# A change to a kernel

A Trainium2 kernel in Tile for eight cores. Each change is traced through the code before it is run; then its result is given, and at the end why.

## The inputs

From the reference program:

~~~python
D_MODEL = 1024
BATCH = 1
SEQ = 1024
DEPTH = 1
SSM_GROUP = 16
SSM_WIDTH = D_MODEL // 2
SSM_GROUPS = SSM_WIDTH // SSM_GROUP
SSM_STATE = 64
CONV_WIDTH = D_MODEL
CONV_K = 3
D_FF = 4 * D_MODEL
NORM_EPS = 1e-6
DT_MIN = 1e-3
DT_MAX = 1e-1
SPLIT_SIZES = (SSM_WIDTH, CONV_WIDTH, CONV_WIDTH, CONV_WIDTH, D_MODEL, D_MODEL)
IN_COLS = sum(SPLIT_SIZES)
SPLIT_POINTS = tuple(int(v) for v in np.cumsum(SPLIT_SIZES)[:-1])
kernel_name = "hybrid_s5_shortconv_gated_block"
~~~

The reference program's inputs, by name, type and shape, before any split over the cores:

~~~text
x: bfloat16 [1, 1024, 1024]
norm_mix_g: bfloat16 [1, 1024]
w_in: bfloat16 [1, 1024, 5632]
b_in: bfloat16 [1, 5632]
lam_re: bfloat16 [1, 32, 64]
lam_im: bfloat16 [1, 32, 64]
log_dt: bfloat16 [1, 32]
ssm_b_re: bfloat16 [1, 32, 64, 16]
ssm_b_im: bfloat16 [1, 32, 64, 16]
ssm_c_re: bfloat16 [1, 32, 16, 64]
ssm_c_im: bfloat16 [1, 32, 16, 64]
ssm_d: bfloat16 [1, 512]
w_glu_a: bfloat16 [1, 512, 1024]
w_glu_b: bfloat16 [1, 512, 1024]
conv_w: bfloat16 [1, 3, 1024]
conv_b: bfloat16 [1, 1024]
w_conv_out: bfloat16 [1, 1024, 1024]
w_out: bfloat16 [1, 1024, 1024]
norm_mlp_g: bfloat16 [1, 1024]
w_ff1: bfloat16 [1, 1024, 4096]
w_ff2: bfloat16 [1, 4096, 1024]
norm_final_g: bfloat16 [1024]
~~~

## The kernel

This version passes the check below. Parts that the changes do not touch are left out, as marked.

~~~python
import contextlib
import concourse.bass as bass
import concourse.tile as tile
from concourse import mybir
from concourse.libnrt import (
    PhysicalAddress,
    get_dma_mask_from_physical,
    logical_to_physical_core_id,
)
from concourse.masks import make_identity
BF = mybir.dt.bfloat16
F32 = mybir.dt.float32
AF = mybir.ActivationFunctionType
OP = mybir.AluOpType
POOL = mybir.EngineType.Pool
ORDERED = {mybir.EngineType.SP, mybir.EngineType.PE, mybir.EngineType.Activation, mybir.EngineType.DVE, POOL}
EPS = 1e-6
MAGIC = 12582912.0
TWO_PI = 6.283185307179586
KEEP = {
    "x_own", "cols", "g_fin", "w_ga", "w_gb", "w_co", "w_o", "w_f1", "x_tl", "pairs", "z_mine", "z_all",
    "c_mine", "c_all", "g_mine0", "g_mine1", "g_all0", "g_all1", "xg", "ident", "sqrt_eps", "colt",
}
def input_shard_spec():
    every = ("core_a", "core_b", "hbm")
    return {
        "lam_re": (None, every, None),
        "lam_im": (None, every, None),
        "log_dt": (None, every),
        "ssm_b_re": (None, every, None, None),
        "ssm_b_im": (None, every, None, None),
        "ssm_c_re": (None, every, None, None),
        "ssm_c_im": (None, every, None, None),
        "ssm_d": (None, every),
        "conv_w": (None, None, every),
        "conv_b": (None, every),
        "w_ff1": (None, None, "hbm"),
        "w_ff2": (None, "hbm", None),
    }
def _peer(arm, rank):
    lg = arm.logical - arm.logical % 8 + rank
    phys = logical_to_physical_core_id(lg, arm.node_id_4, trn_type="TRN2")
    pa = PhysicalAddress.from_phys(phys)
    return pa, get_dma_mask_from_physical(arm.pa.phys, phys)
def kernel(tc: tile.TileContext, ins: dict, outs: list) -> None:
    nc = tc.nc
    out = outs[0]
    v, s, g, te, sy = nc.vector, nc.scalar, nc.gpsimd, nc.tensor, nc.sync
    pid = sy.partition_id()
    pid_g = g.partition_id()
    with (
        tc.tile_pool(name="sb", bufs=1) as sb,
        tc.tile_pool(name="ps", bufs=1, space=bass.MemoryType.PSUM) as pp,
        contextlib.ExitStack() as early_stack,
    ):
        early = early_stack.enter_context(tc.tile_pool(name="early", bufs=1))
        def T(name, shape, dt=BF):
            return (sb if name in KEEP else early).tile(shape, dt, name=name)
        def PS(tag, shape, dt, bufs):
            return pp.tile(shape, dt, name=tag, tag=tag, bufs=bufs)
        fl = lambda t: t[:].rearrange("p a b c -> p (a b c)")
        f3 = lambda t: t.rearrange("p a b -> p (a b)")
        small = lambda name: T(name, [128, 4], F32)
        w_in = T("w_in", [128, 8, 704])
        rows = T("rows", [16, 128])
        rowt = T("rowt", [21, 128])
        u_bias = T("u_bias", [128, 64])
        ldt = T("ldt", [128, 4])
        cnat = T("cnat", [64, 2, 2, 64])
        ynat = T("ynat", [128, 2, 4, 16])
        x_own = T("x_own", [128, 1, 1024])
        x_tl = T("x_tl", [128, 4, 256])
        g_fin = T("g_fin", [128, 256])
        w_ga = T("w_ga", [128, 4, 1024])
        w_gb = T("w_gb", [128, 4, 1024])
        w_co = T("w_co", [128, 8, 1024])
        w_o = T("w_o", [128, 8, 1024])
        w_f1 = T("w_f1", [128, 8, 2048])
        z_mine = T("z_mine", [128, 4, 128])
        z_all = T("z_all", [128, 4, 128])
        c_mine = T("c_mine", [128, 8, 128])
        c_all = T("c_all", [128, 8, 128])
        g_mine = [T("g_mine%d" % i, [128, 8, 128]) for i in range(2)]
        g_all = [T("g_all%d" % i, [128, 8, 128]) for i in range(2)]
        cols = T("cols", [128, 16], F32)
        colt = T("colt", [128, 21], F32)
        g_mix = lambda k: cols[:, k : k + 1]
        lam_re, lam_im = cols[:, 8:12], cols[:, 12:16]
        tcol = lambda i: colt[:, i : i + 1]
        xT_own = [T("xT_own%d" % i, [128, 2, 128]) for i in range(4)]
        xT = [T("xT%d" % i, [128, 8, 2, 128]) for i in range(4)]
        xg = T("xg", [128, 8, 128])
        diag = T("diag", [128, 128])
        ssq = T("ssq", [128, 2], F32)
        rstd = T("rstd", [128, 1], F32)
        warm = T("warm", [128, 512])
        ident = T("ident", [128, 128])
        pw_exp = T("pw_exp", [128, 4], F32)
        preload = T("preload", [128, 1], F32)
        pairs = T("pairs", [128, 128], F32)
        sqrt_eps = T("sqrt_eps", [128, 1], F32)
        V0, V1, V2, V3, V4, V5, V6, V7, NK = 0, 9, 18, 26, 34, 42, 50, 51, 52
        kv = T("kv", [128, NK], F32)
# ... lines 104 to 107 left out
        zwin = T("zwin", [128, 4, 240])
        vbuf = T("vbuf", [128, 10, 128])
        skip = T("skip", [128, 4, 128])
        W2PI = 6.28317
        order = contextlib.ExitStack()
        order.enter_context(tc.manual_schedule(engines=ORDERED))
        xsrc = ins["x"][0].rearrange("(c t) d -> c t d", t=8)
        wsrc = ins["w_in"][0].rearrange("(k p) f -> p k f", p=128)
        def load_lam(e, i, nm):
            e.dma_start(
                out=rows[8 + 4 * i : 12 + 4 * i, :].rearrange("g (h n) -> g h n", h=2),
                in_=ins[nm][0].unsqueeze(1).to_broadcast([4, 2, 64]),
            )
        load_lam(s, 0, "lam_re")
        load_lam(s, 1, "lam_im")
        s.dma_start(out=rows[0:8, :], in_=ins["norm_mix_g"][0].rearrange("(k p) -> k p", p=128))
        s.dma_start(out=ldt[:], in_=ins["log_dt"][0].partition_broadcast(128))
        sy.dma_start(out=x_own[:], in_=xsrc[:, bass.ds(pid, 1), :])
        def load_w(i, base):
            sy.dma_start(
                out=w_in[:, :, 64 + 128 * i : 192 + 128 * i],
                in_=wsrc[:, :, bass.ds(pid * 128 + base, 128)],
            )
        sy.dma_start(out=w_in[:, :, 0:64], in_=wsrc[:, :, bass.ds(pid * 64, 64)])
        load_w(1, 1536)
        load_w(2, 2560)
        for i, cn in enumerate(("ssm_c_re", "ssm_c_im")):
            sy.dma_start(
                out=cnat[:, i, :, :],
                in_=ins[cn][0].rearrange("g c n -> (g c) n").unsqueeze(1).to_broadcast([64, 2, 64]),
            )
        def load_b(e, i, bn):
            for h in range(2):
                e.dma_start(out=ynat[64 * h : 64 * h + 64, i, :, :], in_=ins[bn][0].rearrange("g n c -> n g c"))
        load_b(sy, 0, "ssm_b_re")
        sy.dma_start(out=rowt[0:8, :], in_=ins["norm_mlp_g"][0].rearrange("(k p) -> k p", p=128))
        sy.dma_start(out=rowt[13:16, :], in_=ins["conv_w"][0])
        sy.dma_start(out=rowt[16:17, :], in_=ins["conv_b"][:, :])
        def load_rowt():
            g.dma_start(
                out=rowt[17:21, :].rearrange("g (t a) -> g t a", t=8),
                in_=ins["ssm_d"][0].rearrange("(g a) -> g a", a=16).unsqueeze(1).to_broadcast([4, 8, 16]),
            )
            g.dma_start(out=u_bias[:], in_=ins["b_in"][0, bass.ds(pid_g * 64, 64)].partition_broadcast(128))
        def load_rowt2():
            g.dma_start(
                out=rowt[11:13, :],
                in_=ins["b_in"][0, 3584:5632].rearrange("(r i p) -> i r p", i=2, p=128)[:, bass.ds(pid_g, 1), :],
            )
            g.dma_start(
                out=rowt[8:11, :],
                in_=ins["b_in"][0, 512:3584].rearrange("(i r p) -> i r p", i=3, p=128)[:, bass.ds(pid_g, 1), :],
            )
        def load_tail():
            for n in range(4):
                a = slice(256 * n, 256 * n + 256)
                g.dma_start(
                    out=x_tl[32 * n : 32 * n + 32, :, :],
                    in_=xsrc[:, bass.ds(pid_g, 1), a].rearrange("(b q) o d -> q b (o d)", b=4),
                )
                g.dma_start(out=g_fin[32 * n : 32 * n + 32, :], in_=ins["norm_final_g"][a].partition_broadcast(32))
        def touch(t):
            g.memset(t, 0.0)
        def load_late_w_in():
            touch(w_in[0:1, 0, 64:65])
            load_w(0, 512)
            sy.dma_start(out=w_in[:, :, 448:704], in_=wsrc[:, :, bass.ds(pid * 256 + 3584, 256)])
        def load_glu():
            for dst, name in ((w_gb, "w_glu_b"), (w_ga, "w_glu_a")):
                src = ins[name][0].rearrange("(r g a) d -> g r a d", r=8, g=4)
                for gi in range(4):
                    sy.dma_start(out=dst[:, gi, :], in_=src[gi])
        def load_k8(dst, name, gate):
            src = ins[name][0].rearrange("(k p) d -> p k d", p=128)
            for k in range(8):
                if gate:
                    touch(dst[0:1, k, 0:1])
                sy.dma_start(out=dst[:, k, :], in_=src[:, k, :])
        f1src = ins["w_ff1"][0].rearrange("(k p) f -> p k f", p=128)
        def load_f1(n, gate):
            for i in range(n[0], n[1]):
                h, k = divmod(i, 8)
                a = slice(1024 * h, 1024 * h + 1024)
                if gate:
                    g.memset(w_f1[0:1, k, a.start : a.start + 1], 0.0)
                sy.dma_start(out=w_f1[:, k, a], in_=f1src[:, k, a])
        def xTh(half, k):
            return xT[k % 4][:, 4 * half : 4 * half + 4, k // 4, :]
        def project(half, col):
            ps = PS("mm", [128, 512], F32, 5)
            for k in range(8):
                te.matmul(ps[:], w_in[:, k, col : col + 128], xTh(half, k), start=k == 0, stop=k == 7)
            return ps
        p4 = lambda ps: ps[:].rearrange("p (t c) -> p t c", t=4)
        def gate(ps, half, i):
            s.activation(g_mine[i][:, 4 * half : 4 * half + 4, :], p4(ps), AF.Sigmoid, bias=tcol(11 + i))
        cg = T("cg", [128, 8, 128])
        cb_ = T("cbg", [128, 8, 128])
        halves = [slice(0, 4), slice(4, 8)]
        def conv_gate(half, ps):
            s.activation(cg[:, halves[half], :], p4(ps), AF.Identity, bias=tcol(9))
        def conv_value(half, ps):
            v.scalar_tensor_tensor(out=vbuf[:, 2 + 4 * half : 6 + 4 * half, :], in0=p4(ps), scalar=tcol(10), in1=cg[:, halves[half], :], op0=OP.add, op1=OP.mult)
        def conv_out_gate(half):
            ps = project(half, 64)
            s.activation(cb_[:, halves[half], :], p4(ps), AF.Identity, bias=tcol(8))
        dt_t, lrdt, theta, turns = small("dt_t"), small("lrdt"), small("theta"), small("turns")
# ... lines 215 to 218 left out
        ex = T("ex", [128, 4, NK], F32)
# ... lines 220 to 232 left out
        C1, C2 = 6.28125, 0.0019350051879882812
        C3 = TWO_PI - C1 - C2
        pair_of = lambda t: t.unsqueeze(2).to_broadcast([128, 4, 2])
        per_col = lambda t: t[:].unsqueeze(2).to_broadcast([128, 4, NK])
        per_group = lambda t: t[:].unsqueeze(1).to_broadcast([128, 4, NK])
        def ts(o, i, a, op0, b=None, op1=None):
            if op1 is None:
                v.tensor_scalar(out=o, in0=i, scalar1=a, scalar2=None, op0=op0)
            else:
                v.tensor_scalar(out=o, in0=i, scalar1=a, scalar2=b, op0=op0, op1=op1)
        def reduce_angle(c):
            v.scalar_tensor_tensor(out=theta[:], in0=turns[:], scalar=-c, in1=theta[:], op0=OP.mult, op1=OP.add)
        def rot_fraction(i):
            v.scalar_tensor_tensor(out=rot[:, i], in0=rot[:, i], scalar=-MAGIC, in1=base[:], op0=OP.add, op1=OP.subtract)
        def rot_sine(i):
            s.activation(rot[:, i], rot[:, i], AF.Sin, scale=-W2PI, bias=rb[:, i : i + 1])
        def cmul(e, out_t, n, x1, x2, v1, v2, tag):
            t1 = early.tile([128, 4, n, 16], F32, name=tag + "1", tag=tag + "1", bufs=1)
            t2 = early.tile([128, 4, n, 16], F32, name=tag + "2", tag=tag + "2", bufs=1)
            for tt, xx, vi in ((t1, x1, v1), (t2, x2, v2)):
                a = xx.unsqueeze(2).to_broadcast([128, 4, n, 16])
                b = pwr[:, :, vi : vi + n].unsqueeze(3).to_broadcast([128, 4, n, 16])
                e.tensor_tensor(out=tt[:], in0=a, in1=b, op=OP.mult)
            e.tensor_tensor(out=fl(out_t), in0=fl(t1), in1=fl(t2), op=OP.add)
        def warm_up(n):
            for _ in range(n):
                te.matmul(psw_[:], warm[:, 0:128], warm[:], start=True, stop=True)
        with tc.collective(
            replica_groups=[list(range(8))],
            shared_outs=[t[:] for t in xT] + [z_all[:], c_all[:], g_all[0][:], g_all[1][:]],
            sems=8,
        ) as cc:
            s_x = cc.sems[0:4]
            s_z, s_c, s_g = cc.sems[4], cc.sems[5], cc.sems[6:8]
            v.memset(warm[:], 0.0)
            v.memset(pw_exp[:], -0.5)
            make_identity(nc, ident[:])
            iota = lambda o, pat, base: g.iota(o, pattern=pat, base=base, channel_multiplier=0, allow_small_or_imprecise_dtypes=True)
            iota(kv[:, 0:18].rearrange("p (a b) -> p a b", a=2), [[0, 2], [1, 9]], 0)
            iota(kv[:, 18:34].rearrange("p (a b) -> p a b", a=2), [[0, 2], [1, 8]], 1)
            iota(kv[:, 34:50].rearrange("p (a b) -> p a b", a=2), [[0, 2], [-1, 8]], 7)
# ... lines 274 to 287 left out
            psw_ = PS("mm", [128, 512], F32, 5)
            warm_up(6)
            s.activation(preload[:], pw_exp[:, 0:1], AF.Exp)
            ts(pairs[:, 0:32], ident[:, 0:32], 1.0, OP.mult)
            for n in range(1, 4):
                v.tensor_tensor(out=pairs[:, 0:32], in0=pairs[:, 0:32], in1=ident[:, 32 * n : 32 * n + 32], op=OP.add)
            for n in range(1, 4):
                v.tensor_copy(pairs[:, 32 * n : 32 * n + 32], pairs[:, 0:32])
            load_b(g, 1, "ssm_b_im")
            load_rowt()
            psr = PS("tp", [128, 16], BF, 3)
            te.transpose(psr[:], rows[:], ident[0:16, 0:16])
            v.tensor_copy(cols[:], psr[:])
            warm_up(1)
            xo = x_own[:, 0, :]
            s.activation(cg[:, 0:4].rearrange("p t c -> p (t c)"), xo[:, 512:1024], AF.Square, scale=1.0 / 32, accum_out=ssq[:, 1:2])
            v.scalar_tensor_tensor(
                out=cb_[:, 0:4].rearrange("p t c -> p (t c)"),
                in0=xo[:, 0:512],
                scalar=1.0 / 1024,
                in1=xo[:, 0:512],
                op0=OP.mult,
                op1=OP.mult,
                accum_out=ssq[:, 0:1],
            )
            s.activation(dt_t[:], ldt[:], AF.Exp)
            v.scalar_tensor_tensor(out=rstd[:], in0=ssq[:, 0:1], scalar=EPS, in1=ssq[:, 1:2], op0=OP.add, op1=OP.add)
            g.tensor_tensor(out=rstd[:], in0=rstd[:], in1=pw_exp[:, 0:1], op=OP.pow)
            load_rowt2()
            v.tensor_tensor(out=theta[:], in0=lam_im, in1=dt_t[:], op=OP.mult)
            v.tensor_tensor(out=lrdt[:], in0=lam_re, in1=dt_t[:], op=OP.mult)
            pxg = [PS("mm", [128, 4, 128], BF, 5) for _ in range(2)]
            for k in range(8):
                te.transpose(pxg[k // 4][:, k % 4, :], xo[:, 128 * k : 128 * k + 128], ident[:])
            for b in range(2):
                s.activation(xg[:, 4 * b : 4 * b + 4, :], pxg[b][:], AF.Copy)
            warm_up(1)
            ts(turns[:], theta[:], 1.0 / TWO_PI, OP.mult, MAGIC, OP.add)
            v.tensor_tensor(out=ex[:], in0=per_col(lrdt), in1=per_group(kv), op=OP.mult)
            ts(turns[:], turns[:], -MAGIC, OP.add)
            v.tensor_scalar(out=diag[:], in0=ident[:], scalar1=rstd[:, 0:1], scalar2=None, op0=OP.mult)
            reduce_angle(C1)
            reduce_angle(C2)
            reduce_angle(C3)
            for i in range(4):
                pf = PS("tp", [128, 2, 128], F32, 3)
                for j in range(2):
                    k = i + 4 * j
                    te.matmul(pf[:, j, :], xo[:, 128 * k : 128 * k + 128], diag[:], start=True, stop=True)
                if i % 2 == 0:
                    gain = cols[:, i : i + 5 : 4].unsqueeze(2).to_broadcast([128, 2, 128])
                    v.tensor_tensor(out=xT_own[i][:], in0=pf[:], in1=gain, op=OP.mult)
                else:
                    for j in range(2):
                        s.activation(xT_own[i][:, j, :], pf[:, j, :], AF.Copy, scale=g_mix(i + 4 * j))
                inc = cc.remote_dma_broadcast_einops(xT[i][:], xT_own[i][:], remote_sem=s_x[i], repeat="R p k c -> S p R k c")
                cc.wait_inc(s_x[i], inc, acquire=[xT[i][:]])
            load_late_w_in()
            load_glu()
            load_k8(w_co, "w_conv_out", False)
            warm_up(5)
            pcs = [PS("tp", [128, 64], BF, 3) for _ in range(2)]
            for i in range(2):
                te.transpose(pcs[i][:], cnat[:, i].rearrange("p h n -> p (h n)"), ident[0:64, 0:64])
            warm_up(4)
            s.activation(rho[:], lrdt[:], AF.Exp, scale=8.0)
            s.activation(ex[:], ex[:], AF.Exp)
            ts(f1[:], theta[:], 1.0 / TWO_PI, OP.mult, -0.5, OP.max)
            v.tensor_tensor(out=den[:], in0=lam_re, in1=lam_re, op=OP.mult)
            ts(f1[:], f1[:], 0.5, OP.min, 8.0, OP.mult)
            v.tensor_tensor(out=dn2[:], in0=lam_im, in1=lam_im, op=OP.mult)
            ts(f8r[:], f1[:], MAGIC, OP.add)
            v.tensor_tensor(out=den[:], in0=den[:], in1=dn2[:], op=OP.add)
            ts(f8r[:], f8r[:], -MAGIC, OP.add)
            v.reciprocal(den[:], den[:])
            v.tensor_sub(f8[:], f1[:], f8r[:])
            ts(f1[:], f1[:], 0.125, OP.mult)
            psu = PS("mm", [128, 8, 64], F32, 5)
            pcg = [PS("mm", [128, 512], F32, 5) for _ in range(2)]
            pcv = [PS("mm", [128, 512], F32, 5) for _ in range(2)]
            def column_u(k):
                for t in range(8):
                    te.matmul(psu[:, t, :], xT[k % 4][:, t, k // 4, :], w_in[:, k, 0:64], start=k == 0 and t == 0, stop=k == 7 and t == 7)
            def column_gate(k):
                for h in range(2):
                    te.matmul(pcg[h][:], w_in[:, k, 192:320], xTh(h, k), start=k == 0, stop=k == 7)
            def column_value(h, k):
                te.matmul(pcv[h][:], w_in[:, k, 320:448], xTh(h, k), start=k == 0, stop=k == 7)
            for i in range(4):
                for k in (i, i + 4):
                    column_gate(k)
                if i == 0:
                    for k in (0, 4):
                        column_value(0, k)
                        column_value(1, k)
                if i == 2:
                    pst = PS("tp", [128, 21], BF, 3)
                    te.transpose(pst[:], rowt[:], ident[0:21, 0:21])
                for k in (i, i + 4):
                    column_u(k)
            rest = [(h, k) for h in range(2) for k in (1, 5, 2, 6, 3, 7)]
            def fill(n):
                for _ in range(n):
                    column_value(*rest.pop(0))
            g.tensor_tensor(
                out=base[:],
                in0=f8[:].unsqueeze(2).to_broadcast([128, 4, 128]),
                in1=cidx[:].unsqueeze(1).to_broadcast([128, 4, 128]),
                op=OP.mult,
            )
            v.tensor_tensor(out=cyc[:], in0=per_col(f1), in1=per_group(kv), op=OP.mult)
            v.tensor_tensor(out=cyc[:], in0=cyc[:], in1=per_group(ph), op=OP.add)
            ts(cyr[:], cyc[:], MAGIC, OP.add)
            v.scalar_tensor_tensor(out=cyc[:], in0=cyr[:], scalar=-MAGIC, in1=cyc[:], op0=OP.add, op1=OP.subtract)
            for i in range(2):
# ... lines 403 to 443 left out
            def direct(gi):
                for t in range(8):
                    te.matmul(
                        psd[:, gi, 16 * t : 128],
                        zwin[:, gi, 112 - 16 * t : 240 - 16 * t],
                        ca[:, gi, 0 : 8 - t, :].rearrange("p k a -> p (k a)"),
                        start=t == 0,
                        stop=t == 7,
                    )
# ... lines 453 to 463 left out
            lag = T("lag", [128, 4, 128], F32)
            s.activation(lag[:], psd[:], AF.Copy)
            s.activation(preload[:], pw_exp[:, 0:1], AF.Gelu_apprx_tanh)
            cmul(g, cas, 8, xc[:, 0], xc[:, 1], V2, V3, "ca")
            g.tensor_tensor(out=dl[:], in0=lag[:], in1=skip[:], op=OP.add)
            g.tensor_copy(decay[:], rho[:].unsqueeze(2).to_broadcast([128, 4, 128]))
            g.memset(decay[:, :, 0:1], 0.0)
            xgain = colt[:, 0:8].unsqueeze(2).to_broadcast([128, 8, 128])
            g.tensor_tensor(out=xg[:], in0=xg[:], in1=xgain, op=OP.mult)
            load_tail()
            psw = PS("mm", [128, 4, 128], F32, 5)
            psx = PS("mm", [128, 4, 128], F32, 5)
            for gi in range(4):
                te.matmul(psw[:, gi, :], wT[:, gi, :], uT[:, gi, :], start=True, stop=True)
            for gi in range(4):
                te.matmul(psx[:, gi, :], wTs[:, gi, :], uT[:, gi, :], start=True, stop=True)
            fill(10)
            v1 = T("v1", [128, 4, 128], F32)
            v2 = T("v2", [128, 4, 128], F32)
# ... lines 483 to 488 left out
            p1 = early.tile([128, 4, 128], BF, name="p1", tag="u_p1", bufs=1)
# ... lines 490 to 493 left out
            conv_value(1, pcv[1])
            psy = PS("mm", [128, 4, 128], F32, 5)
            for gi in range(4):
                te.matmul(psy[:, gi, :], dl[:, gi, :], uT[:, gi, :], start=True, stop=False)
                te.matmul(psy[:, gi, 1:128], ca[:, gi, 1:9, :].rearrange("p k a -> p (k a)"), p1[:, gi, 0:127], start=False, stop=False)
                te.matmul(psy[:, gi, 1:128], cas[:, gi].rearrange("p k a -> p (k a)"), p2[:, gi, 0:127], start=False, stop=True)
            s.activation(f3(z_mine[:]), f3(psy[:]), AF.Gelu_apprx_tanh)
            inc = cc.remote_dma_broadcast_einops(z_all[:], z_mine[:], remote_sem=s_z, rearrange="R (S a) g c -> S (R a) g c")
            load_k8(w_o, "w_out", True)
            cc.wait_inc(s_z, inc, acquire=[z_all[:]])
            v.tensor_copy(vbuf[:, 0:2, 1:128], vbuf[:, 8:10, 0:127])
            o1 = T("o1", [128, 8, 128], F32)
            o2 = T("o2", [128, 8, 128], F32)
            ts(o1[:], vbuf[:, 0:8, :], tcol(13), OP.mult, tcol(16), OP.add)
            v.scalar_tensor_tensor(out=o2[:], in0=vbuf[:, 1:9, :], scalar=tcol(14), in1=o1[:], op0=OP.mult, op1=OP.add)
            conv_out_gate(1)
            v.scalar_tensor_tensor(out=o1[:], in0=vbuf[:, 2:10, :], scalar=tcol(15), in1=o2[:], op0=OP.mult, op1=OP.add)
            v.tensor_tensor(out=c_mine[:], in0=o1[:], in1=cb_[:], op=OP.mult)
            inc = cc.remote_dma_broadcast_einops(c_all[:], c_mine[:], remote_sem=s_c, rearrange="R p S c -> S p R c")
            cc.wait_inc(s_c, inc, acquire=[c_all[:]])
            for i in range(2):
                for half in range(2):
                    gate(project(half, 448 + 128 * i), half, i)
                inc = cc.remote_dma_broadcast_einops(g_all[i][:], g_mine[i][:], remote_sem=s_g[i], rearrange="R p S c -> S p R c")
                load_f1(((0, 2), (2, 16))[i], True)
                cc.wait_inc(s_g[i], inc, acquire=[g_all[i][:]])
        early_stack.close()
        early = early_stack.enter_context(tc.tile_pool(name="late", bufs=1, reuse_waits="tile"))
        w_f2 = T("w_f2", [128, 16, 1024])
        src = ins["w_ff2"][0].rearrange("(k p) d -> p k d", p=128)
        for k in range(16):
            sy.dma_start(out=w_f2[:, k, :], in_=src[:, k, :])
        order.close()
        preload2 = T("preload2", [128, 1], F32)
# ... lines 528 to 539 left out
        ) as cc:
# ... lines 541 to 562 left out
            for b in range(2):
                psc = PS("mm", [128, 4, 128], F32, 5)
                for j in range(4):
                    c0 = 512 * b + 128 * j
                    for k in range(8):
                        te.matmul(psc[:, j, :], w_co[:, k, c0 : c0 + 128], c_all[:, k, :], start=k == 0, stop=k == 7)
                a = slice(4 * b, 4 * b + 4)
                yb = early.tile([128, 4, 128], F32, name="yb", tag="yb", bufs=1)
                for i in range(2):
                    v.tensor_tensor(out=by_r(yb[:])[:, :, i, :], in0=by_r(psc[:])[:, :, i, :], in1=g_all[i][:, 4 + 2 * b : 6 + 2 * b, :], op=OP.mult)
                v.tensor_tensor(out=m_t[:, a, :], in0=yb[:], in1=ya[:, a, :], op=OP.add)
            mo = T("mo", [128, 8, 128])
            psos = [PS("mm", [128, 4, 128], F32, 5) for _ in range(2)]
            for kh in range(2):
                for b in range(2):
                    for j in range(4):
                        c0 = 512 * b + 128 * j
                        for k in range(4 * kh, 4 * kh + 4):
                            te.matmul(psos[b][:, j, :], w_o[:, k, c0 : c0 + 128], m_t[:, k, :], start=k == 0 and j == 0, stop=k == 7 and j == 3)
            for b in range(2):
                pso = psos[b]
                for j in range(4):
                    k = 4 * b + j
                    v.scalar_tensor_tensor(out=hg[:, k, :], in0=pso[:, j, :], scalar=tcol(k), in1=xg[:, k, :], op0=OP.mult, op1=OP.add)
                s.activation(mo[:, 4 * b : 4 * b + 4, :], pso[:], AF.Copy)
            for arm in tc.SwitchCoreId([POOL], n=256):
                pa, mask = _peer(arm, (arm.logical % 8) ^ 1)
                cc.remote_dma(hg_p[:], hg[:], remote_sem=s_h, pid=pa.pnc, routing_id=pa.rid, dma_engine_mask=mask)
                cc.wait_inc(s_h, mask.bit_count(), acquire=[hg_p[:]])
            h = T("h", [128, 4, 256], F32)
            sq = T("sqh", [128, 256])
            pth = PS("tp", [128, 4, 2, 128], BF, 3)
            ssq_h = T("ssq_h", [128, 4], F32)
            inv_h = T("inv_h", [128, 4], F32)
            def residual():
                for b in range(4):
                    for j in range(2):
                        for n in range(4):
                            te.transpose(pth[32 * n : 32 * n + 32, b, j, :], mo[:, 2 * n + j, 32 * b : 32 * b + 32], ident[:], tile_position=(0, 32 * n))
                for b in range(2):
                    a = slice(2 * b, 2 * b + 2)
                    v.tensor_tensor(out=f3(h[:, a]), in0=pth[:, a].rearrange("p a b c -> p (a b c)"), in1=f3(x_tl[:, a]), op=OP.add)
                for b in range(4):
                    s.activation(sq[:], h[:, b], AF.Square, accum_out=ssq_h[:, b : b + 1])
            def residual_scale():
                psh = PS("tp", [128, 4], F32, 3)
                te.matmul(psh[:], pairs[:], ssq_h[:], start=True, stop=True)
                v.tensor_scalar(out=ms_h[:], in0=psh[:], scalar1=1.0 / 1024, scalar2=EPS, op0=OP.mult, op1=OP.add)
                v.reciprocal(inv_h[:], ms_h[:])
            f_own = T("f_own", [128, 16, 128])
            f_par = T("f_par", [128, 16, 128])
            for src_t, dst_t, nm in ((hg, f_own, "a"), (hg_p, f_par, "b")):
                for b in range(4):
# ... lines 616 to 622 left out
                    r = early.tile([128, 4, 128], BF, name="relu", tag="relu", bufs=2)
# ... lines 624 to 627 left out
                    if nm == "a" and b == 2:
                        residual_scale()
            def ff2(f_t, b, hook=None, seed=None):
                ps = PS("mm", [128, 256], F32, 5)
                if seed is not None:
# ... lines 633 to 648 left out
            for b in range(4):
                ps = ff2(f_par, b)
                s.activation(part[:, b, :], ps[:], AF.Copy)
                if b % 2 == 1:
                    a = slice(b - 1, b + 1)
                    for arm in tc.SwitchCoreId([POOL], n=256):
                        pa, mask = _peer(arm, (arm.logical % 8) ^ 1)
                        cc.remote_dma(part_p[:, a], part[:, a], remote_sem=s_p[b // 2], pid=pa.pnc, routing_id=pa.rid, dma_engine_mask=mask)
                        cc.wait_inc(s_p[b // 2], mask.bit_count(), acquire=[part_p[:, a]])
            ssf = T("ssf", [128, 4], F32)
            hn = T("hn", [128, 4, 256], F32)
            rf = T("rf", [128, 4], F32)
            def add_partner(b):
                v.scalar_tensor_tensor(out=h[:, b], in0=part_p[:, b], scalar=inv_h[:, b : b + 1], in1=h[:, b], op0=OP.mult, op1=OP.add)
            def add_own(b, ps):
                v.scalar_tensor_tensor(out=h[:, b], in0=ps[:], scalar=inv_h[:, b : b + 1], in1=h[:, b], op0=OP.mult, op1=OP.add)
                s.activation(sq[:], h[:, b], AF.Square, accum_out=ssf[:, b : b + 1])
                v.tensor_tensor(out=hn[:, b], in0=h[:, b], in1=g_fin[:], op=OP.mult)
            def square_last(ps):
                c = inv_h[:, 3:4]
                s.activation(sq[:], ps[:], AF.Square, scale=c, accum_out=ssf[:, 3:4])
                v.scalar_tensor_tensor(out=hn[:, 3], in0=ps[:], scalar=c, in1=g_fin[:], op0=OP.mult, op1=OP.mult)
            def finish(b):
# ... lines 672 to 680 left out
                for arm in tc.SwitchCoreId([POOL], n=256):
                    me = arm.logical % 8
                    if me == 0:
# ... lines 684 to 687 left out
                        for i in range(len(parts)):
                            cc.wait_inc(s_f[b + i], total, acquire=[rank0[:, b]])
                    else:
                        pa, mask = _peer(arm, 0)
# ... lines 692 to 710 left out
        rest = out[0].rearrange("(b q rh rl) d -> b rh q (rl d)", b=4, q=32, rh=4)
# ... lines 712 to 722 left out
~~~

## The check

Each version is built for the chip and then run in the instruction-level simulator with its race detector on. The run must end, and the outputs must be finite and agree with the reference within bounds. A version can fail by a data race, a semaphore race, a deadlock, NaN or inf, wrong values, a read of memory that it has not written, or a refusal by the build. The simulator fills memory that was never written with NaN and refuses most reads of bytes that still belong to an earlier tile. Tile gives a tile its slot at its first write; tiles of one tag take their slots in the order in which the code first writes them, while other ready work may be reordered; a deadlock over slots is found when the kernel is built.

## Change 1, to the kernel above

~~~diff
--- before.py
+++ after.py
@@ -18,12 +18,13 @@
 MAGIC = 12582912.0
 TWO_PI = 6.283185307179586
 KEEP = {
-    "x_own", "cols", "g_fin", "w_ga", "w_gb", "w_co", "w_o", "w_f1", "x_tl", "pairs", "z_mine", "z_all",
-    "c_mine", "c_all", "g_mine0", "g_mine1", "g_all0", "g_all1", "xg", "ident", "sqrt_eps", "colt",
+    "x_own", "cols", "g_fin", "w_ga", "w_gb", "w_co", "w_o", "w_f1", "pairs", "z_mine", "z_all",
+    "c_mine", "c_all", "g_mine0", "g_mine1", "g_all0", "g_all1", "xg", "xr", "ident", "sqrt_eps", "colt",
 }
 def input_shard_spec():
     every = ("core_a", "core_b", "hbm")
     return {
+        "x": (None, every, None),
         "lam_re": (None, every, None),
         "lam_im": (None, every, None),
         "log_dt": (None, every),
@@ -46,8 +47,6 @@
     nc = tc.nc
     out = outs[0]
     v, s, g, te, sy = nc.vector, nc.scalar, nc.gpsimd, nc.tensor, nc.sync
-    pid = sy.partition_id()
-    pid_g = g.partition_id()
     with (
         tc.tile_pool(name="sb", bufs=1) as sb,
         tc.tile_pool(name="ps", bufs=1, space=bass.MemoryType.PSUM) as pp,
@@ -68,8 +67,7 @@
         ldt = T("ldt", [128, 4])
         cnat = T("cnat", [64, 2, 2, 64])
         ynat = T("ynat", [128, 2, 4, 16])
-        x_own = T("x_own", [128, 1, 1024])
-        x_tl = T("x_tl", [128, 4, 256])
+        x_own = T("x_own", [128, 1024])
         g_fin = T("g_fin", [128, 256])
         w_ga = T("w_ga", [128, 4, 1024])
         w_gb = T("w_gb", [128, 4, 1024])
@@ -87,9 +85,11 @@
         g_mix = lambda k: cols[:, k : k + 1]
         lam_re, lam_im = cols[:, 8:12], cols[:, 12:16]
         tcol = lambda i: colt[:, i : i + 1]
-        xT_own = [T("xT_own%d" % i, [128, 2, 128]) for i in range(4)]
-        xT = [T("xT%d" % i, [128, 8, 2, 128]) for i in range(4)]
+        xT_own = [T("xT_own%d" % i, [128, 16, 2, 8]) for i in range(4)]
+        xT = [T("xT%d" % i, [128, 128, 2, 8]) for i in range(4)]
         xg = T("xg", [128, 8, 128])
+        xr_own = T("xr_own", [128, 8, 8, 16])
+        xr = T("xr", [128, 8, 8, 16])
         diag = T("diag", [128, 128])
         ssq = T("ssq", [128, 2], F32)
         rstd = T("rstd", [128, 1], F32)
@@ -111,18 +111,18 @@
         W2PI = 6.28317
         order = contextlib.ExitStack()
         order.enter_context(tc.manual_schedule(engines=ORDERED))
-        xsrc = ins["x"][0].rearrange("(c t) d -> c t d", t=8)
         wsrc = ins["w_in"][0].rearrange("(k p) f -> p k f", p=128)
         def load_lam(e, i, nm):
             e.dma_start(
                 out=rows[8 + 4 * i : 12 + 4 * i, :].rearrange("g (h n) -> g h n", h=2),
                 in_=ins[nm][0].unsqueeze(1).to_broadcast([4, 2, 64]),
             )
-        load_lam(s, 0, "lam_re")
+        s.dma_start(out=x_own[:], in_=ins["x"][0])
+        load_lam(sy, 0, "lam_re")
+        pid = sy.partition_id()
+        pid_g = g.partition_id()
+        s.dma_start(out=rows[0:8, :], in_=ins["norm_mix_g"][0].rearrange("(k p) -> k p", p=128))
         load_lam(s, 1, "lam_im")
-        s.dma_start(out=rows[0:8, :], in_=ins["norm_mix_g"][0].rearrange("(k p) -> k p", p=128))
-        s.dma_start(out=ldt[:], in_=ins["log_dt"][0].partition_broadcast(128))
-        sy.dma_start(out=x_own[:], in_=xsrc[:, bass.ds(pid, 1), :])
         def load_w(i, base):
             sy.dma_start(
                 out=w_in[:, :, 64 + 128 * i : 192 + 128 * i],
@@ -130,7 +130,7 @@
             )
         sy.dma_start(out=w_in[:, :, 0:64], in_=wsrc[:, :, bass.ds(pid * 64, 64)])
         load_w(1, 1536)
-        load_w(2, 2560)
+        sy.dma_start(out=ldt[:], in_=ins["log_dt"][0].partition_broadcast(128))
         for i, cn in enumerate(("ssm_c_re", "ssm_c_im")):
             sy.dma_start(
                 out=cnat[:, i, :, :],
@@ -160,12 +160,10 @@
             )
         def load_tail():
             for n in range(4):
-                a = slice(256 * n, 256 * n + 256)
                 g.dma_start(
-                    out=x_tl[32 * n : 32 * n + 32, :, :],
-                    in_=xsrc[:, bass.ds(pid_g, 1), a].rearrange("(b q) o d -> q b (o d)", b=4),
+                    out=g_fin[32 * n : 32 * n + 32, :],
+                    in_=ins["norm_final_g"][256 * n : 256 * n + 256].partition_broadcast(32),
                 )
-                g.dma_start(out=g_fin[32 * n : 32 * n + 32, :], in_=ins["norm_final_g"][a].partition_broadcast(32))
         def touch(t):
             g.memset(t, 0.0)
         def load_late_w_in():
@@ -192,7 +190,7 @@
                     g.memset(w_f1[0:1, k, a.start : a.start + 1], 0.0)
                 sy.dma_start(out=w_f1[:, k, a], in_=f1src[:, k, a])
         def xTh(half, k):
-            return xT[k % 4][:, 4 * half : 4 * half + 4, k // 4, :]
+            return xT[k % 4][:, :, k // 4, 4 * half : 4 * half + 4].rearrange("p c t -> p t c")
         def project(half, col):
             ps = PS("mm", [128, 512], F32, 5)
             for k in range(8):
@@ -259,7 +257,7 @@
                 te.matmul(psw_[:], warm[:, 0:128], warm[:], start=True, stop=True)
         with tc.collective(
             replica_groups=[list(range(8))],
-            shared_outs=[t[:] for t in xT] + [z_all[:], c_all[:], g_all[0][:], g_all[1][:]],
+            shared_outs=[t[:] for t in xT] + [xr[:], z_all[:], c_all[:], g_all[0][:], g_all[1][:]],
             sems=8,
         ) as cc:
             s_x = cc.sems[0:4]
@@ -295,11 +293,7 @@
                 v.tensor_copy(pairs[:, 32 * n : 32 * n + 32], pairs[:, 0:32])
             load_b(g, 1, "ssm_b_im")
             load_rowt()
-            psr = PS("tp", [128, 16], BF, 3)
-            te.transpose(psr[:], rows[:], ident[0:16, 0:16])
-            v.tensor_copy(cols[:], psr[:])
-            warm_up(1)
-            xo = x_own[:, 0, :]
+            xo = x_own[:]
             s.activation(cg[:, 0:4].rearrange("p t c -> p (t c)"), xo[:, 512:1024], AF.Square, scale=1.0 / 32, accum_out=ssq[:, 1:2])
             v.scalar_tensor_tensor(
                 out=cb_[:, 0:4].rearrange("p t c -> p (t c)"),
@@ -310,41 +304,58 @@
                 op1=OP.mult,
                 accum_out=ssq[:, 0:1],
             )
-            s.activation(dt_t[:], ldt[:], AF.Exp)
             v.scalar_tensor_tensor(out=rstd[:], in0=ssq[:, 0:1], scalar=EPS, in1=ssq[:, 1:2], op0=OP.add, op1=OP.add)
             g.tensor_tensor(out=rstd[:], in0=rstd[:], in1=pw_exp[:, 0:1], op=OP.pow)
             load_rowt2()
-            v.tensor_tensor(out=theta[:], in0=lam_im, in1=dt_t[:], op=OP.mult)
-            v.tensor_tensor(out=lrdt[:], in0=lam_re, in1=dt_t[:], op=OP.mult)
+            psr = PS("tp", [128, 16], BF, 3)
+            te.transpose(psr[:], rows[:], ident[0:16, 0:16])
+            v.tensor_copy(cols[:], psr[:])
             pxg = [PS("mm", [128, 4, 128], BF, 5) for _ in range(2)]
             for k in range(8):
                 te.transpose(pxg[k // 4][:, k % 4, :], xo[:, 128 * k : 128 * k + 128], ident[:])
             for b in range(2):
-                s.activation(xg[:, 4 * b : 4 * b + 4, :], pxg[b][:], AF.Copy)
+                s.activation(
+                    xr_own[:, :, 4 * b : 4 * b + 4, :].rearrange("p t k c -> p k c t"),
+                    pxg[b][:].rearrange("p k (c t) -> p k c t", t=8),
+                    AF.Copy,
+                )
             warm_up(1)
-            ts(turns[:], theta[:], 1.0 / TWO_PI, OP.mult, MAGIC, OP.add)
-            v.tensor_tensor(out=ex[:], in0=per_col(lrdt), in1=per_group(kv), op=OP.mult)
-            ts(turns[:], turns[:], -MAGIC, OP.add)
             v.tensor_scalar(out=diag[:], in0=ident[:], scalar1=rstd[:, 0:1], scalar2=None, op0=OP.mult)
-            reduce_angle(C1)
-            reduce_angle(C2)
-            reduce_angle(C3)
             for i in range(4):
                 pf = PS("tp", [128, 2, 128], F32, 3)
                 for j in range(2):
                     k = i + 4 * j
                     te.matmul(pf[:, j, :], xo[:, 128 * k : 128 * k + 128], diag[:], start=True, stop=True)
                 if i % 2 == 0:
-                    gain = cols[:, i : i + 5 : 4].unsqueeze(2).to_broadcast([128, 2, 128])
-                    v.tensor_tensor(out=xT_own[i][:], in0=pf[:], in1=gain, op=OP.mult)
+                    gain = cols[:, i : i + 5 : 4].unsqueeze(2).unsqueeze(3).to_broadcast([128, 2, 16, 8])
+                    v.tensor_tensor(
+                        out=xT_own[i][:].rearrange("p c k t -> p k c t"),
+                        in0=pf[:].rearrange("p k (c t) -> p k c t", t=8),
+                        in1=gain,
+                        op=OP.mult,
+                    )
                 else:
                     for j in range(2):
-                        s.activation(xT_own[i][:, j, :], pf[:, j, :], AF.Copy, scale=g_mix(i + 4 * j))
-                inc = cc.remote_dma_broadcast_einops(xT[i][:], xT_own[i][:], remote_sem=s_x[i], repeat="R p k c -> S p R k c")
+                        s.activation(xT_own[i][:, :, j, :], pf[:, j, :].rearrange("p (c t) -> p c t", t=8), AF.Copy, scale=g_mix(i + 4 * j))
+                inc = cc.remote_dma_broadcast_einops(
+                    xT[i][:].rearrange("p (r c) k t -> p r (c k t)", r=8),
+                    xT_own[i][:].rearrange("p c k t -> p (c k t)"),
+                    remote_sem=s_x[i],
+                    repeat="R p f -> S p R f",
+                )
                 cc.wait_inc(s_x[i], inc, acquire=[xT[i][:]])
             load_late_w_in()
             load_glu()
             load_k8(w_co, "w_conv_out", False)
+            s.activation(dt_t[:], ldt[:], AF.Exp)
+            v.tensor_tensor(out=theta[:], in0=lam_im, in1=dt_t[:], op=OP.mult)
+            v.tensor_tensor(out=lrdt[:], in0=lam_re, in1=dt_t[:], op=OP.mult)
+            ts(turns[:], theta[:], 1.0 / TWO_PI, OP.mult, MAGIC, OP.add)
+            v.tensor_tensor(out=ex[:], in0=per_col(lrdt), in1=per_group(kv), op=OP.mult)
+            ts(turns[:], turns[:], -MAGIC, OP.add)
+            reduce_angle(C1)
+            reduce_angle(C2)
+            reduce_angle(C3)
             warm_up(5)
             pcs = [PS("tp", [128, 64], BF, 3) for _ in range(2)]
             for i in range(2):
@@ -367,7 +378,7 @@
             pcv = [PS("mm", [128, 512], F32, 5) for _ in range(2)]
             def column_u(k):
                 for t in range(8):
-                    te.matmul(psu[:, t, :], xT[k % 4][:, t, k // 4, :], w_in[:, k, 0:64], start=k == 0 and t == 0, stop=k == 7 and t == 7)
+                    te.matmul(psu[:, t, :], xT[k % 4][:, :, k // 4, t], w_in[:, k, 0:64], start=k == 0 and t == 0, stop=k == 7 and t == 7)
             def column_gate(k):
                 for h in range(2):
                     te.matmul(pcg[h][:], w_in[:, k, 192:320], xTh(h, k), start=k == 0, stop=k == 7)
@@ -468,8 +479,6 @@
             g.tensor_tensor(out=dl[:], in0=lag[:], in1=skip[:], op=OP.add)
             g.tensor_copy(decay[:], rho[:].unsqueeze(2).to_broadcast([128, 4, 128]))
             g.memset(decay[:, :, 0:1], 0.0)
-            xgain = colt[:, 0:8].unsqueeze(2).to_broadcast([128, 8, 128])
-            g.tensor_tensor(out=xg[:], in0=xg[:], in1=xgain, op=OP.mult)
             load_tail()
             psw = PS("mm", [128, 4, 128], F32, 5)
             psx = PS("mm", [128, 4, 128], F32, 5)
@@ -499,6 +508,7 @@
                 te.matmul(psy[:, gi, 1:128], cas[:, gi].rearrange("p k a -> p (k a)"), p2[:, gi, 0:127], start=False, stop=True)
             s.activation(f3(z_mine[:]), f3(psy[:]), AF.Gelu_apprx_tanh)
             inc = cc.remote_dma_broadcast_einops(z_all[:], z_mine[:], remote_sem=s_z, rearrange="R (S a) g c -> S (R a) g c")
+            inc_x = cc.remote_dma_broadcast_einops(xr[:], xr_own[:], remote_sem=s_c, rearrange="R p S k c -> S p R k c")
             load_k8(w_o, "w_out", True)
             cc.wait_inc(s_z, inc, acquire=[z_all[:]])
             v.tensor_copy(vbuf[:, 0:2, 1:128], vbuf[:, 8:10, 0:127])
@@ -510,13 +520,16 @@
             v.scalar_tensor_tensor(out=o1[:], in0=vbuf[:, 2:10, :], scalar=tcol(15), in1=o2[:], op0=OP.mult, op1=OP.add)
             v.tensor_tensor(out=c_mine[:], in0=o1[:], in1=cb_[:], op=OP.mult)
             inc = cc.remote_dma_broadcast_einops(c_all[:], c_mine[:], remote_sem=s_c, rearrange="R p S c -> S p R c")
-            cc.wait_inc(s_c, inc, acquire=[c_all[:]])
+            cc.wait_inc(s_c, inc + inc_x, acquire=[c_all[:], xr[:]])
             for i in range(2):
                 for half in range(2):
                     gate(project(half, 448 + 128 * i), half, i)
                 inc = cc.remote_dma_broadcast_einops(g_all[i][:], g_mine[i][:], remote_sem=s_g[i], rearrange="R p S c -> S p R c")
                 load_f1(((0, 2), (2, 16))[i], True)
                 cc.wait_inc(s_g[i], inc, acquire=[g_all[i][:]])
+                if i == 0:
+                    xgain = colt[:, 0:8].unsqueeze(2).unsqueeze(2).to_broadcast([128, 8, 8, 16])
+                    g.tensor_tensor(out=xg[:].rearrange("p k (r c) -> p k r c", r=8), in0=xr[:].rearrange("p r k c -> p k r c"), in1=xgain, op=OP.mult)
         early_stack.close()
         early = early_stack.enter_context(tc.tile_pool(name="late", bufs=1, reuse_waits="tile"))
         w_f2 = T("w_f2", [128, 16, 1024])
@@ -571,7 +584,8 @@
                 for i in range(2):
                     v.tensor_tensor(out=by_r(yb[:])[:, :, i, :], in0=by_r(psc[:])[:, :, i, :], in1=g_all[i][:, 4 + 2 * b : 6 + 2 * b, :], op=OP.mult)
                 v.tensor_tensor(out=m_t[:, a, :], in0=yb[:], in1=ya[:, a, :], op=OP.add)
-            mo = T("mo", [128, 8, 128])
+            mo = T("mo", [128, 8, 128], F32)
+            h_t = T("h_t", [128, 8, 128])
             psos = [PS("mm", [128, 4, 128], F32, 5) for _ in range(2)]
             for kh in range(2):
                 for b in range(2):
@@ -589,6 +603,14 @@
                 pa, mask = _peer(arm, (arm.logical % 8) ^ 1)
                 cc.remote_dma(hg_p[:], hg[:], remote_sem=s_h, pid=pa.pnc, routing_id=pa.rid, dma_engine_mask=mask)
                 cc.wait_inc(s_h, mask.bit_count(), acquire=[hg_p[:]])
+            for b in range(2):
+                a = slice(4 * b, 4 * b + 4)
+                g.tensor_tensor(
+                    out=h_t[:, a, :].rearrange("p k (r c) -> p k r c", r=8),
+                    in0=mo[:, a, :].rearrange("p k (r c) -> p k r c", r=8),
+                    in1=xr[:, :, a, :].rearrange("p r k c -> p k r c"),
+                    op=OP.add,
+                )
             h = T("h", [128, 4, 256], F32)
             sq = T("sqh", [128, 256])
             pth = PS("tp", [128, 4, 2, 128], BF, 3)
@@ -598,10 +620,10 @@
                 for b in range(4):
                     for j in range(2):
                         for n in range(4):
-                            te.transpose(pth[32 * n : 32 * n + 32, b, j, :], mo[:, 2 * n + j, 32 * b : 32 * b + 32], ident[:], tile_position=(0, 32 * n))
+                            te.transpose(pth[32 * n : 32 * n + 32, b, j, :], h_t[:, 2 * n + j, 32 * b : 32 * b + 32], ident[:], tile_position=(0, 32 * n))
                 for b in range(2):
                     a = slice(2 * b, 2 * b + 2)
-                    v.tensor_tensor(out=f3(h[:, a]), in0=pth[:, a].rearrange("p a b c -> p (a b c)"), in1=f3(x_tl[:, a]), op=OP.add)
+                    v.tensor_copy(f3(h[:, a]), pth[:, a].rearrange("p a b c -> p (a b c)"))
                 for b in range(4):
                     s.activation(sq[:], h[:, b], AF.Square, accum_out=ssq_h[:, b : b + 1])
             def residual_scale():
~~~

### Trace

1. The diff in order.
- KEEP: `x_tl` goes, `xr` comes.
- Shard spec: `x` is split on axis 1.
- `pid`, `pid_g` move below the first loads.
- `x_own` becomes [128, 1024]; `x_tl` is removed.
- `xT_own` is [128, 16, 2, 8], `xT` is [128, 128, 2, 8]; `xr_own` and `xr` are new, [128, 8, 8, 16].
- Load list: x and the norm gain go on `s`, `lam_re` on `sy`; the line `load_w(2, 2560)` is replaced by the `ldt` load.
- `load_tail` loads `g_fin` only.
- `xTh` and `column_u` index the new layout.
- `shared_outs` gains `xr[:]`.
- The `rows` transpose and the `dt_t` to `theta` chain move later; `pxg` drains into `xr_own`.
- The x broadcasts are flattened.
- The old `xg` multiply goes; an `xr` broadcast on `s_c` is added, with a summed wait; `xg` is formed from `xr`.
- `mo` becomes F32; `h_t` is new; the residual transposes `h_t` and copies it.

2. Tokens. With 1024 rows over eight cores, core r holds rows 128r to 128r+127. Local row 8c+t is global chunk 16r+c, step t. Is the old order, chunk-major 128 columns per t, kept? `pf[:]` splits 128 as `(c t)` with t=8 and is written through `"p c k t -> p k c t"`. For i=0 the pair is k=0 and 4, for i=2 it is 2 and 6, for i=3 it is 3 and 7. Sender r fills chunk range 16r to 16r+15 through `"p (r c) k t -> p r (c k t)"`; 16·2·8 = 256 elements on both sides. `xTh` returns [128, 4, 128] with t outer and chunk inner, so `p4` still reads t then c. `column_u` takes `[:, :, k // 4, t]`, a [128, 128] operand of step 16. The layouts agree.

3. `pid` order. The first use is `wsrc[:, :, bass.ds(pid * 64, 64)]`, after the new assignment; the `pid_g` helpers are called later still. Closed by those positions.

4. Weight loads: does every column of `w_in` still have a writer? The tile is [128, 8, 704], and `load_w(i, base)` writes columns 64+128i to 192+128i.
- 0:64 is loaded directly.
- `load_w(1, 1536)` writes 192:320.
- `load_late_w_in` calls `load_w(0, 512)`, which writes 64:192, and then loads 448:704.
- i=2 would write 320:448. Its only printed call was `load_w(2, 2560)`, which the diff deletes; the line in its place is `sy.dma_start(out=ldt[:], ...)`.

No added line of the diff contains `load_w(2` or a destination over 320:448. The touch in `load_late_w_in` covers only column 64.

5. Does anything read 320:448? `column_value(h, k)` is `te.matmul(pcv[h][:], w_in[:, k, 320:448], xTh(h, k), ...)`. At i=0 of the column loop, k=0 and k=4 run `column_value(0, k)` and `column_value(1, k)`. `rest` holds twelve more calls, such as (0, 1) and (1, 7); `fill(10)` is printed. `conv_value(1, pcv[1])` then drains the bank into `vbuf`. So the stationary operand of the first `column_value(0, 0)` is 128 columns per partition that no printed line writes.

6. Could an unseen line load them? Lines 104 to 107 precede the definition of `load_w`; lines 274 to 287 come before the read and are left out. The diff does not change them, and the passing version had its load of these columns at the deleted line. Nothing printed points to a second one. Hunk positions add no room: `@@ -130,7 +130,7` and `@@ -160,12 +160,10` show no net lines in between. The bytes of 320:448 are therefore never written in this version, and the read comes on every schedule. It has no ordering partner either, so no wait can help.

7. The other places, briefly. `s_c` carries two broadcasts. Could `cc.wait_inc(s_c, inc + inc_x, ...)` pass early? The DMA page of the Trainium skill warns that two DMAs sharing a semaphore can meet an intermediate threshold. Here the threshold is the sum of both, so neither `c_all` nor `xr` is released before all increments of both have arrived. This closes on the sum.

8. `xr`. The source `xr_own` is [p, t, k, c], written through `"p t k c -> p k c t"` for k 0 to 3 and then 4 to 7, so both halves are covered before the broadcast. `"R p S k c -> S p R k c"` gives core S its step t=S as [p, R, k, c]. `xg` reads it as `"p r k c -> p k r c"` against `xgain` [128, 8, 8, 16], inside the i==0 trip and after the `s_c` wait. `hg` reads `xg` only in the second collective. Closed by the `acquire=[c_all[:], xr[:]]` list.

9. `xr_own` is in `early`, and its read by the broadcast is inside the first collective, before `early_stack.close()`. `xr` is in KEEP, so it stays allocated for the `h_t` add.

10. Moved chain. `ldt` is loaded on `sy` and `dt_t` is computed before `theta`, `lrdt` and `ex`; the later `rho` and `f1` lines follow them. `cols` is written before the gain and `g_mix` uses in the `pf` loop. Both orders hold.

11. Residual. `h_t` is a GpSimd add of two SBUF operands, F32 `mo` and bf16 `xr`, which needs no PSUM. The transposes take bf16 `h_t` into bf16 `pth`, matching dtypes as the PSUM page of the Trainium skill requires of a transpose. Chunk 32b+q lands on partition 32n+q, where `x_tl` used to be added. The sum is now rounded once to bf16, a small change. The hook that calls `residual` is partly left out.

12. Weighing. The certain fault is step 5's: the value-branch weights have lost their load, and the first reader is the i=0 trip of the column loop. No other place gave a fault. The label could be a read of unwritten memory, or NaN in the matmul result, since unwritten bytes hold NaN. The read itself is met first, so the forecast is a failure on a read of memory never written, with NaN as the rival name.

Verdict before the run: it reads memory that it has not written, or goes out of bounds (chance of passing: 3 in 100).

### Result

The version read memory that it had not written, or went out of bounds.

~~~text
concourse.bass_interp.WorkerFailure: Worker process crashed during simulation: 1 (exit code 1), 2 (exit code 1), 3 (exit code 1), 4 (exit code 1), 5 (exit code 1), 6 (exit code 1), 7 (exit code 1), 8 (exit code 1)
Worker 1 raised RuntimeError: Attempt to read data for sbuf tensor w_in_103 (id: 6) accessed memory that's uninitialized
(The other workers' errors are in this exception's `raised`, and on stderr.)
~~~

## Trying a fix

Steps 4 to 6 found this fault. The message's `w_in_103` is the tile `w_in`, and workers 1 to 8 all crashed; it prints no columns. The line set off is the deleted `load_w(2, 2560)`, the writer of 320:448, which goes back beside `load_w(1, 1536)`.

~~~diff
--- before.py
+++ after.py
@@ -131,4 +131,5 @@
         sy.dma_start(out=w_in[:, :, 0:64], in_=wsrc[:, :, bass.ds(pid * 64, 64)])
         load_w(1, 1536)
+        load_w(2, 2560)
         sy.dma_start(out=ldt[:], in_=ins["log_dt"][0].partition_broadcast(128))
         for i, cn in enumerate(("ssm_c_re", "ssm_c_im")):
~~~

With 0:64, 64:192, 192:320, 320:448 and 448:704 loaded, all 704 columns have a writer, and `column_value` reads the same weights as before the change. The load adds no tile. What remains is a hidden second fault after the first matmuls: the `xr` exchange on `s_c`, or the bf16 sum in `h_t`. Both read sound in the printed lines, so a pass is likely. Chance of passing: 85 in 100.

The patched version passed the check.

The run confirms that the missing load was the only fault the check meets; the patched version was not run on a chip. The patch cures the fault by writing the bytes. It gives up only the removal of that load from the early `sy` list, where it again stands ahead of `cnat`, and now of `ldt`. `load_late_w_in`, which is also called before the column loop, would be another place for it.

## Why change 1 failed

What decides is the check's own rule, confirmed by the message: a matmul's read of weights that were never written is refused. No order or semaphore is involved. Before the change the early `sy` list held `load_w(2, 2560)`, the one printed load of columns 320:448 of `w_in`; the change deleted it and kept the reads in `column_value`. That the matmul of `column_value(0, 0)` is the reported reader is likely, not shown.

A chip's result would suffer too (not run): the value branch would multiply by whatever SBUF held there, giving wrong convolution values.

The trace in hindsight. Step 4 decided it by listing the writers of `w_in` by column, and step 5 tied the gap to its first reader. Step 6 rested partly on left-out lines; the failing result, whose message prints no columns, and the pass once 320:448 is loaded again together settle that nothing there loads them in time. Step 12's rival, NaN, is settled too: the read is refused first.

Step 7's sum holds: both broadcasts push into `s_c`, and the wait asks for `inc + inc_x`, so no partial count releases `xr` or `c_all`. Step 11 left the hook that calls `residual` open. The failing run stopped before it, but the patched version ran through it and passed, with the bf16 rounding of `h_t` inside the bounds.

To carry over. When a diff moves or replaces loads that fill one tile by column ranges, list the range of each remaining writer and check that every range that any later instruction reads is still written before that read.
